# A change to a kernel

A Trainium2 kernel in raw Bass. Each change is traced through the code before it is run; then its result is given, and at the end why.

## The inputs

From the reference program:

~~~python
D_MODEL = 2048
BATCH = 1
SEQ = 256
DEPTH = 1
PLE_DIM = 256
MIX_WIDTH = D_MODEL
HG_KEY = 128
HG_VAL = 128
HG_WIDTH = MIX_WIDTH // 2
HG_HEADS = HG_WIDTH // HG_KEY
ATT_HEAD_DIM = 128
ATT_WIDTH = MIX_WIDTH - HG_WIDTH
ATT_HEADS = ATT_WIDTH // ATT_HEAD_DIM
DILATED_BRANCHES = ((128, 1), (512, 4), (2048, 16))
ATT_BLOCK = 128
CHUNK = 64
D_FF = 5632
CONV_WIDTH = 3
EPS = 1e-6
IN_SIZES = (HG_WIDTH, HG_WIDTH, HG_WIDTH, HG_WIDTH, ATT_WIDTH, ATT_WIDTH, ATT_WIDTH)
IN_COLS = sum(IN_SIZES)
Q_BLOCK = 128
MIX_WIDTH_2 = D_MODEL
DIFF_HEADS = 4
DIFF_QK_DIM = 128
DIFF_V_DIM = 2 * DIFF_QK_DIM
DIFF_WIDTH = DIFF_HEADS * DIFF_V_DIM
GMLP_CHUNK = 128
GMLP_GROUPS = 8
GMLP_GROUP_DIM = 128
GMLP_WIDTH = GMLP_GROUPS * GMLP_GROUP_DIM
IN_DIM = 3 * DIFF_HEADS * 2 * DIFF_QK_DIM // 2 * 2 // 2 * 1 + 0
IN_DIM = 2 * (DIFF_HEADS * 2 * DIFF_QK_DIM) + DIFF_WIDTH + 2 * GMLP_WIDTH
NUM_BUCKETS = 32
MAX_DISTANCE = 128
FFN_HIDDEN = ((8 * D_MODEL // 3 + 255) // 256) * 256
def setup_inputs(seed=0):
    out = dict(first_inputs(seed))
    for name, value in second_inputs(seed + 1).items():
        if name != "x":
            out[name + "_2"] = value
    return out
def setup_inputs(seed=0):
    import zlib
    import numpy as np
    out = dict(_drawn_inputs(seed))
    spreads = {}
    factors = {'conv_b': 2.922,
     'ffn_norm_g_2': 2.906,
     'lambda_q1_2': 5.532,
     'lambda_k2_2': 64.0,
     'subln_g_2': 3.622,
     'gmlp_ln_g_2': 5.632,
     'gmlp_ln_b_2': 23.254,
     'gmlp_b_2': 4.703}
    for name, (base, spread) in spreads.items():
        noise = np.random.default_rng([zlib.crc32(name.encode()), seed]).standard_normal(out[name].shape)
        drawn = base * np.exp(spread * noise) if base else spread * noise
        out[name] = __import__('jax').numpy.asarray(drawn.astype(out[name].dtype))
    for name, factor in factors.items():
        out[name] = (out[name] * factor).astype(out[name].dtype)
    return out
~~~

## The kernel

This version passes the check below. Parts that the changes do not touch are left out, as marked.

~~~python
from contextlib import ExitStack
import concourse.bass as bass
import numpy as np
from concourse import mybir
ALU = mybir.AluOpType
ACT = mybir.ActivationFunctionType
AX = mybir.AxisListType
F32 = mybir.dt.float32
F32R = mybir.dt.float32r
U32 = mybir.dt.uint32
P = 128
S = 256
D = 2048
KT = D // P
# ... lines 15 to 26 left out
PHASES = [("in1", 7, 8, 4), ("out1", 2, 8, 4), ("up", 11, 8, 4), ("down1", 1, 22, 11),
# ... lines 28 to 47 left out
    last = [None] * RAW
    for name, iters, body, per in PHASES:
# ... lines 50 to 63 left out
def two_blocks_program(nc: bass.Bass, t: dict, out: bass.AP):
    plan = stream_plan()
    ctx = ExitStack()
    with ctx:
        def sb(name, shape, dt=F32):
            return ctx.enter_context(nc.sbuf_tensor(name, shape, dt))
        sems = {}
        def sem(name):
            if name not in sems:
                sems[name] = ctx.enter_context(nc.semaphore(name))
            return sems[name]
        raw = [sb(f"raw{i}", [P, CH]) for i in range(RAW)]
        w_hi = [sb(f"w_hi{i}", [P, CH], F32R) for i in range(SPLIT)]
        w_lo = [sb(f"w_lo{i}", [P, CH], F32R) for i in range(SPLIT)]
        h = sb("h", [P, KT, S])
        with nc.sbuf_tensor("xa_work", [P, KT * 2 * S], F32) as xa_work:
            pass
        xa = sb("xa", [P, KT, 2 * S], F32R)
        with nc.sbuf_tensor("g_work", [P, FT * 2 * S], F32) as g_work:
            pass
        g = sb("g", [P, FT, 2 * S], F32R)
        cols = sb("cols", [P, 498])
        ident = sb("ident", [P, P])
        ones = sb("ones", [P, P])
        scale = sb("scale", [P, S])
        root = sb("root", [P, S])
        part = sb("part", [P, S])
        with nc.sbuf_tensor("ff", [P, 16, S], F32) as ff:
            pass
        ff_place = sb("ff_place", [P, 12, S])
        p_x = sb("p_x", [P, 2, 2 * S], F32R)
        ff_sum = [ff[:, 4 * i:4 * i + 4, :] for i in range(2)]
        ff_out = [ff[:, 4 * i + 8:4 * i + 12, :] for i in range(2)]
# ... lines 97 to 102 stand in the diff
        col = {}
        at = 0
        for rows in ROW_TILES:
# ... lines 106 to 108 left out
        def c_of(name, first, n):
            return cols[:, col[name] + first:col[name] + first + n]
        def gw(a, n):
            return g_work[:, a:a + n]
        def xw(a, n):
            return xa_work[:, a:a + n]
        def ffw(a, n):
            return ff[:, :, :].rearrange("p k t -> p (k t)")[:, a:a + n]
        def tiles(ap):
            return ap.rearrange("p (k t) -> p k t", t=S)
        def over_tokens(c, n):
            return c.rearrange("p (k o) -> p k o", o=1).broadcast_to([P, n, S])
# ... lines 121 to 136 left out
        x_in = gw(0, 4096)
        rows_in = gw(4096, 640).rearrange("p (r c) -> p r c", c=P)
        y1, y2 = gw(0, 4096), xw(4096, 4096)
        bias = gw(10240, 1024).rearrange("p (h k) -> p h k", h=4)
# ... lines 141 to 157 left out
        NPH = [name for name, *_ in PHASES]
# ... lines 159 to 161 left out
        def iterations(eng, ph, body, peel=0, unroll=False, tail=0):
            n = plan[ph]["iters"]
            if unroll or n - peel - tail < 2:
                for i in range(n):
                    body(i)
                return
            for i in range(peel):
                body(i)
            with eng.Fori(peel, n - tail) as i:
                body(i)
            for i in range(n - tail, n):
                body(i)
        def steps(by_iteration):
            return lambda i: by_iteration[i]() if isinstance(i, int) and i in by_iteration else None
        @block.sync
        def _(sp):
            def weight(w, k0, nk, c0, n):
                return w.rearrange("(k p) n -> p k n", p=P)[:, k0:k0 + nk, bass.ds(c0, n)]
            def load(ph, i, j, src):
# ... lines 181 to 186 left out
                sp.dma_start(raw[s][:, :].rearrange("p (k n) -> p k n", k=k), src).then_inc(sem(f"raw_landed{s}"), 16)
            def columns(ph, mats, width, kts=KT, at=None, order=None, peel=0, column=None, after=None):
                def body(i):
# ... lines 190 to 205 left out
            def x_part(q0, nq):
                for a in range(2):
                    sp.dma_start(x_in[:, a * D + 512 * q0:a * D + 512 * (q0 + nq)],
                                 t["x"][0, a * P:(a + 1) * P, 512 * q0:512 * (q0 + nq)]).then_inc(sem(f"x_landed{q0}"), 16)
# ... lines 210 to 225 left out
            def load_p(ph, src):
                def f():
                    sp.wait_ge(sem(f"{ph}_product"), plan[ph]["iters"])
                    sp.dma_start(p_in.rearrange("p (a d) -> p a d", a=2), src).then_inc(sem("p_landed"), 16)
# ... lines 230 to 237 left out
            for hd in range(4):
                skew = bass.AP(bias_dram.tensor, bias_dram.offset + hd * 512, [[1, P], [1, S]])
                sp.dma_start(bias[:, hd, :], skew).then_inc(sem("bias_landed"), 16)
# ... lines 241 to 243 left out
            columns("in2", [(t["w_in_2"][0], 0), (t["w_in_2"][0], 512)], 1024, peel=5,
                    column=lambda i: 1024 * IN2_ORDER[i])
            columns("out2", [(t["w_out_2"][0], 0), (t["w_out_2"][0], 512)], 1024, order=OUT_ORDER)
# ... lines 247 to 253 left out
            for a in range(2):
                sp.wait_ge(sem("out_rows"), 2 * a + 2)
                sp.wait_ge(sem("out_rows_too"), 2 * a + 2)
                sp.dma_start(out[0].rearrange("(a p) d -> p a d", p=P)[:, a, :],
                             gw(a * D, D)).then_inc(sem("out_stored"), 16)
            sp.wait_ge(sem("out_stored"), 32)
# ... lines 260 to 266 stand in the diff
        def bank(n, k=1):
            return ps[:, n:n + k, :].rearrange("p b c -> p (b c)")
        def read(ph):
# ... lines 270 to 280 left out
        def x_bank(q):
            return 4 + 2 * (q % 2)
# ... lines 283 to 285 left out
        def _(pool):
            n_pool = [0]
            def then(ins):
                n_pool[0] += 1
                ins.then_inc(sem("pool_order"), 1)
                pool.wait_ge(sem("pool_order"), n_pool[0])
# ... lines 292 to 294 left out
            pool.memset(ones[:, :], 1.0).then_inc(sem("const_ready"), 1)
            pool.memset(eps[:, :], EPS).then_inc(sem("const_ready"), 1)
# ... lines 297 to 321 left out
            for l in range(3, 8):
# ... lines 323 to 327 left out
                pool.tensor_tensor(e1, border, b1, ALU.subtract).then_inc(sem("level_rel"), 1)
                pool.tensor_tensor(e2, b2, border, ALU.subtract).then_inc(sem("level_rel"), 1)
            def feed_forward(ph):
                val = ff_out[1] if ph == "up" else ff_sum[1]
                prod = ff_sum[0]
                def body(i):
# ... lines 334 to 341 left out
                    pool.tensor_tensor(g[:, bass.ds(i * 4, 4), S:2 * S], prod[:, :, :],
                                       g[:, bass.ds(i * 4, 4), 0:S].bitcast(F32),
                                       ALU.subtract).then_inc(sem(f"{ph}_low"), 1)
# ... lines 345 to 359 left out
            pool.memset(bias[0:CHUNK, :, S - CHUNK:S], NEG).then_inc(sem("bias_masked"), 1)
# ... lines 361 to 363 left out
        def _(act):
            A = nc.scalar.activation
            def high(ph, i, j):
# ... lines 367 to 374 left out
                A(w_hi[j % SPLIT][:, :], raw[s][:, :], ACT.Copy).then_inc(sem("w_hi_ready"), 1)
            norms = [0]
            squared = [0]
            scaled = [0]
            def square(src):
                n = squared[0]
                if n >= 2:
                    act.wait_ge(sem("squares_summed"), n - 1)
                squared[0] += 1
                A(ff_sum[n % 2][:, :, :], src, ACT.Square).then_inc(sem("squared"), 1)
            def root_table():
                A(stat[:, 63:64], eps[:, 0:1], ACT.Sqrt).then_inc(sem("table_loaded"), 1)
            def roots():
                norms[0] += 1
                act.wait_ge(sem("token_sums"), norms[0])
                A(root[:, :], bank(7)[:, 0:S], ACT.Sqrt, bias=eps[:, 0:1], scale=1.0 / D).then_inc(sem("rooted"), 1)
            def high_part(x, q, src):
                A(x[:, 4 * q:4 * q + 4, 0:S], src, ACT.Copy).then_inc(sem("factor_high"), 1)
            def first(f):
                return lambda i: f() if isinstance(i, int) and i == 0 else None
            def stream(ph, at=None, peel=0, unroll=False, tail=0, started=False):
                at = at or {}
                last = ph == NPH[-1]
                def body(i):
                    for j in range(plan[ph]["body"]):
                        if not (last and i == plan[ph]["iters"] - 1 and j + SPLIT >= plan[ph]["body"]) \
                                and not (started and isinstance(i, int) and i == 0 and j == 0):
                            high(ph, i, j + SPLIT)
                        if j in at:
                            at[j](i)
                iterations(act, ph, body, peel=peel, unroll=last or unroll, tail=tail)
            for r, rows in enumerate(ROW_TILES):
                a = 0
                for name, n in rows:
                    src = t["conv_w"][0, int(name[-1])] if name[:-1] == "conv_w" else \
                        t[name] if name == "final_norm_g_2" else t[name][0]
                    act.dma_start(rows_in[a:a + n, r, :], src.rearrange("(n c) -> n c", c=P)).then_inc(sem("rows_landed"), 16)
                    a += n
            act.dma_start(rb_in[0:4, :], t["rel_bias_2"].rearrange("b h -> h b"),
                          allow_slow_non_contiguous=True).then_inc(sem("rb_landed"), 16)
            act.wait_ge(sem("const_ready"), 2)
            def x_copy(q):
# ... lines 417 to 439 stand in the diff
                act.wait_ge(sem("lam_sums"), 2)
                A(lam[:, 2:4], lam[:, 0:2], ACT.Exp).then_inc(sem("lam_exp"), 1)
            def gate_sigmoid():
                act.wait_ge(sem("in1_evacuated"), 4)
                A(z[:, 2048:4096], z[:, 2048:4096], ACT.Sigmoid).then_inc(sem("f_sigmoid"), 1)
            def query_silu():
# ... lines 446 to 452 left out
            def decay(l):
                act.wait_ge(sem("level_rel"), l + 1 if l < 3 else 2 * l - 1)
                A(e_ring[l % 2], e_ring[l % 2], ACT.Exp).then_inc(sem("level_decay"), 1)
            def values(n, dst):
                act.wait_ge(sem("v_transposed"), n)
                A(dst, bank(4, 4), ACT.Copy).then_inc(sem("v_tokens"), 1)
            def exponentials(n, rows):
                act.wait_ge(sem("att_max"), n)
                for k in range(8):
# ... lines 462 to 469 stand in the diff
                1: steps({5: gate_silu})})
            decay(3)
            values(2, gw(12288, 2048))
            def probabilities(first_row):
                act.wait_ge(sem("att_inverse"), 1)
                for n in range(first_row, first_row + 4):
                    row, c = (p1[:, n, :], 40 + n) if n < 8 else (p0[:, n - 8, :], 24 + n)
                    A(row, row, ACT.Copy, scale=stat[:, c:c + 1]).then_inc(sem("att_probs"), 1)
            for l in range(4, 8):
                decay(l)
                probabilities(4 * (l - 4))
            act.wait_ge(sem("att_transposed"), 1)
            A(pt_att[:, 1024:3072], bank(0, 4), ACT.Copy).then_inc(sem("att_probs_copied"), 1)
            act.wait_ge(sem("att_transposed"), 2)
            A(pt_att[:, 0:1024], bank(0, 2), ACT.Copy).then_inc(sem("att_probs_copied"), 1)
            act.wait_ge(sem("hg_out"), 1)
            A(hg_square, bank(4, 4), ACT.Square).then_inc(sem("hg_squared"), 1)
            act.wait_ge(sem("att_out"), 1)
            for n in range(2):
                high_part(xa, 2 + n, tiles(bank(2 * n, 2)))
            act.wait_ge(sem("hg_sums"), 1)
            A(stat[:, 48:64], bank(4)[:, 0:16], ACT.Sqrt, bias=eps[:, 0:1], scale=1.0 / P).then_inc(sem("hg_rooted"), 1)
# ... lines 492 to 510 left out
            for q in range(4):
# ... lines 512 to 514 left out
                last.then_inc(sem("factor_high"), 1)
# ... lines 516 to 520 left out
            def affine(ph, gr):
                def f(i):
                    act.wait_ge(sem(f"{ph}_summed{gr}"), i + 1)
                    for n in range(4):
                        c = i * 4 + (44 * gr + n)
                        A(ff_out[gr][:, n, :], ff_sum[gr][:, n, :], ACT.Identity,
                          bias=cols[:, bass.ds(c + col["conv_b"], 1)],
                          scale=cols[:, bass.ds(c + col["conv_w2"], 1)]).then_inc(sem(f"{ph}_tap{gr}"), 1)
# ... lines 529 to 535 left out
            def product_high(ph, i):
                act.wait_ge(sem(f"{ph}_product"), i + 1)
                A(g[:, bass.ds(i * 4, 4), 0:S] if not isinstance(i, int) else g[:, 4 * i:4 * i + 4, 0:S],
                  ff_sum[0][:, :, :], ACT.Copy).then_inc(sem(f"{ph}_high"), 1)
# ... lines 540 to 547 left out
            stream("up", {0: lambda i: (first(lambda: two_squares(0))(i), earlier_affine(i)), 1: first(lambda: two_squares(2)),
                          2: earlier_high("up"), 3: first(roots), 4: affine("up", 0), 5: gelu_gate},
                   peel=1, started=True)
            def embed(n):
                act.wait_ge(sem("p_transposed"), n)
                A(p_x[:, :, 0:S], tiles(bank(7)), ACT.Copy).then_inc(sem("p_high"), 1)
# ... lines 554 to 569 left out
            def gated(ph, next_ph):
# ... lines 571 to 575 left out
                def after(n):
                    act.wait_ge(sem(f"{ph}_added"), n + 1)
                    square(tiles(hf)[:, 4 * n:4 * n + 4, :])
                    if next_ph:
                        scaled[0] += 1
                        act.wait_ge(sem("factor_scaled"), scaled[0])
# ... lines 582 to 587 left out
            def masks_turned():
                act.wait_ge(sem("ws_transposed"), 1)
                A(gw(11264, 1024), bank(0, 2), ACT.Copy).then_inc(sem("ws_ready"), 1)
                act.wait_ge(sem("bias_flipped"), 1)
                A(gw(10240, 1024), bank(2, 2), ACT.Copy).then_inc(sem("bias_flipped"), 1)
# ... lines 593 to 595 left out
            def value_squares():
                act.wait_ge(sem("vg_centered"), 1)
                for n in range(2):
                    A(ff_out[n][:, :, :], tiles(gw(8192 + 1024 * n, 1024)), ACT.Square).then_inc(sem("vg_squared"), 1)
            def value_root():
                act.wait_ge(sem("vg_sums"), 2)
                A(part[:, :], bank(0)[:, 0:S], ACT.Sqrt, bias=eps[:, 0:1], scale=1.0 / 1024).then_inc(sem("vg_rooted"), 1)
            def gate_tokens():
                act.wait_ge(sem("vn_transposed"), 1)
                A(gw(8192, 2048), bank(0, 4), ACT.Copy).then_inc(sem("vn_tokens"), 1)
            def map_exponentials(n, rows):
                act.wait_ge(sem("diff_max"), n)
                for k in range(8):
                    c = k + (8 if n == 1 else 0)
                    A(rows[:, k, :], rows[:, k, :], ACT.Exp, bias=stat[:, c:c + 1]).then_inc(sem("diff_exp"), 1)
            def diff_values():
                act.wait_ge(sem("v2_transposed"), 1)
                A(xw(4608, 2048), bank(0, 4), ACT.Copy).then_inc(sem("v2_tokens"), 1)
# ... lines 614 to 616 left out
            def map_copies():
                act.wait_ge(sem("diff_transposed"), 1)
                A(xw(3072, 1536), bank(0, 3), ACT.Copy).then_inc(sem("diff_probs_copied"), 1)
# ... lines 620 to 632 left out
            for n in range(2):
                A(ff_sum[n][:, :, :], tiles(bank(2 * n, 2)), ACT.Square).then_inc(sem("diff_squared"), 1)
            act.wait_ge(sem("diff_sums"), 1)
            A(stat[:, 48:56], bank(4)[:, 0:8], ACT.Sqrt, bias=eps[:, 0:1], scale=1.0 / 256).then_inc(sem("diff_rooted"), 1)
# ... lines 637 to 640 left out
            def added(ph, next_ph, per, stats, n0=0, more=None):
                def after(n):
                    if stats:
# ... lines 644 to 646 left out
                        act.wait_ge(sem("factor_scaled"), scaled[0])
# ... lines 648 to 670 left out
            A(stat[:, 48:50], bank(7)[:, 0:2], ACT.Sqrt, bias=eps[:, 0:1], scale=1.0 / D).then_inc(sem("rooted"), 1)
            act.wait_ge(sem("out_scale_ready"), 1)
            for a in range(2):
                for q in range(2):
                    act.wait_ge(sem("y_transposed"), 7 if a == 0 else 8)
                    b = 4 * a + q
                    A(gw(512 * b, 512), bank(b), ACT.Copy, scale=stat[:, 50 + a:51 + a]).then_inc(sem("out_rows"), 1)
        @block.tensor
        def _(pe):
            mm = nc.tensor.matmul
            norms = [0]
            def rms_sum(ph):
# ... lines 683 to 686 left out
                mm(bank(7)[:, 0:S], ones[:, :], part[:, :], start=True, stop=True).then_inc(sem("token_sums"), 1)
            def transpose_p(ph, n):
                pe.wait_ge(sem("p_landed"), 16 * n)
                pe.wait_ge(sem("banks_read"), plan[ph]["group"])
                for k in range(2):
                    for a in range(2):
# ... lines 693 to 699 stand in the diff
                def body(i):
                    for j in range(pl["body"]):
                        gr, q = divmod(j, per)
                        if norm and isinstance(i, int) and i == 0 and j == norm:
                            rms_sum(ph)
                        if p_no and j == 6:
                            transpose_p(ph, p_no)
                        if p_no and j == per:
# ... lines 708 to 719 stand in the diff
                            pe.wait_ge(sem(name), base + q + 1)
                        pe.wait_ge(sem("w_lo_ready"), chunk_no(ph, i, j) + 1)
                        hi = w_hi[j % SPLIT][:, :].rearrange("p (k n) -> p k n", k=4)
                        lo = w_lo[j % SPLIT][:, :].rearrange("p (k n) -> p k n", k=4)
# ... lines 724 to 729 stand in the diff
                                mm(ps[:, 4 * gr + n, :], hi[:, k, w], x[:, xk, :],
                                   start=(q == 0 and k == 0), stop=False)
# ... lines 732 to 738 stand in the diff
                    hi = w_hi[j][:, :].rearrange("p (k n) -> p k n", k=2)
                    lo = w_lo[j][:, :].rearrange("p (k n) -> p k n", k=2)
                    for n8 in range(8):
                        if n8 % 4 == 0:
                            pe.wait_ge(sem("banks_read"), plan[ph]["group"] + 2 * j + n8 // 4 - 1)
                        for k in range(2):
                            w = slice(n8 * P, (n8 + 1) * P)
                            mm(ps[:, n8, 0:S], hi[:, k, w], p_x[:, k, 0:S], start=(k == 0), stop=False)
                            mm(ps[:, n8, 0:S], hi[:, k, w], p_x[:, k, S:2 * S], start=False, stop=False)
                            last = mm(ps[:, n8, 0:S], lo[:, k, w], p_x[:, k, 0:S], start=False, stop=(k == 1))
                        if n8 == 3:
                            last.then_inc(sem("embed_half"), 1)
                    last.then_inc(sem("chunks_multiplied"), 1)
            pe.wait_ge(sem("ident_ready"), 1)
            def turn_x(q):
# ... lines 754 to 765 stand in the diff
            for r, rows in enumerate(ROW_TILES):
                n = sum(k for _, k in rows)
                last = nc.tensor.transpose(bank(3)[:, at:at + n], rows_in[0:n, r, :], ident[0:n, 0:n])
                at += n
            last.then_inc(sem("cols_transposed"), 1)
            turn_x(1)
            pe.wait_ge(sem("const_ready"), 2)
            def transpose_values(src):
                for n in range(16):
                    last = nc.tensor.transpose(bank(4, 4)[:, n * P:(n + 1) * P], gw(src + n * P, P), ident[:, :])
# ... lines 776 to 779 left out
            def last_queries(zq, zk, b, done):
                for n in range(HH):
                    last = mm(bank(b, 4)[:, n * S:(n + 1) * S], gw(zq + n * S + P, P), gw(zk + n * S, S), start=True, stop=True)
                last.then_inc(sem(done), 1)
            def first_queries(zq, zk, b, done):
                for n in range(HH):
                    last = mm(bank(b, 2)[:, n * P:(n + 1) * P], gw(zq + n * S, P), gw(zk + n * S, P), start=True, stop=True)
# ... lines 787 to 790 left out
            def level(l):
                x = x_ring[l % 2]
                for n in range(16 if l else 8):
# ... lines 794 to 800 left out
                    last = mm(dst, a, b, start=True, stop=True)
                last.then_inc(sem("level_done"), 1)
            def early_first():
                pe.wait_ge(sem("banks_read"), 13)
# ... lines 805 to 811 stand in the diff
            for l in range(1, 9):
                if l < 8:
                    pe.wait_ge(sem("level_factors"), l + 1)
# ... lines 815 to 824 left out
            for n in range(16):
                last = nc.tensor.transpose(bank(0, 4)[:, n * P:(n + 1) * P], p1[:, n % 8, n // 8 * P:(n // 8 + 1) * P],
                                           ident[:, :])
# ... lines 828 to 858 left out
            pe.wait_ge(sem("factor_ready"), FACTOR["out1"] + 2)
# ... lines 860 to 883 left out
            def mean_sum():
                pe.wait_ge(sem("banks_read"), G + 2)
                pe.wait_ge(sem("vg_tiles_summed"), 1)
                mm(bank(4)[:, 0:S], ones[:, :], part[:, :], start=True, stop=True).then_inc(sem("vg_sums"), 1)
            def variance_sum():
                pe.wait_ge(sem("banks_read"), G + 3)
                pe.wait_ge(sem("vg_tiles_summed"), 2)
                mm(bank(0)[:, 0:S], ones[:, :], part[:, :], start=True, stop=True).then_inc(sem("vg_sums"), 1)
# ... lines 892 to 914 left out
            def transpose_maps():
                pe.wait_ge(sem("v2_tokens"), 1)
                pe.wait_ge(sem("diff_probs"), 1)
                for n in range(12):
                    hd = n % 4
                    src = d0[:, 2 * hd, :] if n < 4 else d1[:, 2 * hd, (n // 4 - 1) * P:(n // 4) * P]
# ... lines 921 to 982 left out
        def _(dve):
            V = nc.vector
            n_order = [0]
            def then(ins):
                n_order[0] += 1
                ins.then_inc(sem("dve_order"), 1)
                dve.wait_ge(sem("dve_order"), n_order[0])
            def low(ph, i, j):
                pl = plan[ph]
                if j >= pl["body"]:
                    i, j = i + 1, j - pl["body"]
                dve.wait_ge(sem("w_hi_ready"), chunk_no(ph, i, j) + 1)
                V.tensor_tensor(w_lo[j % SPLIT][:, :], raw[j % RAW][:, :], w_hi[j % SPLIT][:, :].bitcast(F32),
                                ALU.subtract).then_inc(sem("w_lo_ready"), 1)
            norms = [0]
            highs = [0]
            summed = [0]
            def sum_squares():
                n = summed[0]
                summed[0] += 1
                dve.wait_ge(sem("squared"), n + 1)
                src = ff_sum[n % 2][:, :, :].rearrange("p k t -> p t k")
                if n % 4 == 0:
                    V.tensor_reduce(part[:, :], src, AX.X, ALU.add).then_inc(sem("squares_summed"), 1)
                else:
                    then(V.tensor_reduce(root[:, :], src, AX.X, ALU.add))
                    V.tensor_tensor(part[:, :], part[:, :], root[:, :], ALU.add).then_inc(sem("squares_summed"), 1)
                dve.wait_ge(sem("squares_summed"), n + 1)
            def reciprocal_root():
                norms[0] += 1
                dve.wait_ge(sem("rooted"), norms[0])
                V.reciprocal(scale[:, :], root[:, :]).then_inc(sem("scale_ready"), 1)
                dve.wait_ge(sem("scale_ready"), norms[0])
            def low_part(x, q, src):
                highs[0] += 1
                dve.wait_ge(sem("factor_high"), highs[0])
                V.tensor_tensor(x[:, 4 * q:4 * q + 4, S:2 * S], src, x[:, 4 * q:4 * q + 4, 0:S].bitcast(F32),
                                ALU.subtract).then_inc(sem("factor_ready"), 1)
            def apply_gain(gain, q, dst):
                V.tensor_tensor(dst, tiles(hf)[:, 4 * q:4 * q + 4, :], over_tokens(c_of(gain, 4 * q, 4), 4),
                                ALU.mult).then_inc(sem("factor_scaled"), 1)
            def first(f):
                return lambda i: f() if isinstance(i, int) and i == 0 else None
            def stream(ph, evac=None, peel=0, at=None, unroll=False, tail=0, started=False, before=None):
                pl = plan[ph]
                last = ph == NPH[-1]
                per = pl["per"]
                at = at or {}
                def first_evac(i, j):
                    return ph in ("down1", "down2") and i == pl["iters"] - 1 and j == pl["body"] - 1
                def skipped(i, j):
# ... lines 1034 to 1045 stand in the diff
                        if evac and j % per == per - 1:
                            dve.wait_ge(sem("chunks_multiplied"), chunk_no(ph, i, j) + 1)
                            evac(i, j // per)
                            if first_evac(i, j):
                                low(ph, i, j + SPLIT)
                iterations(dve, ph, body, peel=peel, unroll=last or unroll, tail=tail)
            def sum_halves(gr, dst):
                return V.tensor_reduce(dst, halves(gr).rearrange("p b (a t) -> p b t a", a=2), AX.X, ALU.add)
            def slab(ap, i, gr):
                if isinstance(i, int):
# ... lines 1056 to 1058 left out
            e4 = ident[:, :].rearrange("p (a r) -> p r a", r=4)
            e16 = ident[:, :].rearrange("p (a r) -> p r a", r=16)
# ... lines 1061 to 1064 left out
            V.tensor_tensor(modulo.rearrange("p (a r) -> p a r", r=4), modulo.rearrange("p (a r) -> p a r", r=4),
                            stat[:, 0:4].rearrange("p (o r) -> p o r", o=1).broadcast_to([P, 32, 4]),
                            ALU.add).then_inc(sem("modulo_ready"), 1)
# ... lines 1068 to 1093 stand in the diff
                    then(V.tensor_tensor(lam_in[:, n * S:n * S + P], lam_in[:, n * S:n * S + P],
                                         lam_in[:, n * S + P:n * S + S], ALU.mult))
                    V.tensor_reduce(lam[:, n:n + 1], lam_in[:, n * S:n * S + P], AX.X, ALU.add).then_inc(sem("lam_sums"), 1)
                dve.wait_ge(sem("lam_sums"), 2)
                dve.wait_ge(sem("bias_stored"), 16)
            def lower_bounds():
                dve.wait_ge(sem("lb_exp"), 1)
                then(V.reciprocal(lb[:, 16:24], lb[:, 8:16]))
                then(V.tensor_tensor(lb[:, 8:16], lb[:, 8:16], lb[:, 16:24], ALU.mult))
                then(V.tensor_tensor(lb[:, 0:8], lb[:, 8:16], lb[:, 8:16], ALU.subtract))
                then(V.tensor_scalar(lb[:, 24:32], lb[:, 0:8], -1.0, 1.0, ALU.mult, ALU.add))
            def evac_scaled(ph):
                def f(i, gr):
# ... lines 1107 to 1109 left out
                    if ph == "in2" and isinstance(i, int) and i == 0 and gr == 0:
                        reciprocal_root()
                    dve.wait_ge(sem("banks_read"), n)
                    V.tensor_tensor(dst, dst, over_tiles(scale[:, :], 4), ALU.mult).then_inc(sem(f"{ph}_evacuated"), 1)
# ... lines 1114 to 1122 left out
            def split_gate():
                dve.wait_ge(sem("f_ready"), 8)
                V.tensor_scalar(e_ring[0], zf, LOG_SPLIT, None, ALU.max).then_inc(sem("f_split"), 1)
                V.tensor_scalar(e_ring[1], zf, 1.0 / LOG_SPLIT, 1.0, ALU.mult, ALU.min).then_inc(sem("f_split"), 1)
            def keys():
                V.tensor_scalar(hg_k, zf, -1.0, 1.0, ALU.mult, ALU.add).then_inc(sem("keys_ready"), 1)
# ... lines 1129 to 1131 left out
            def scan():
# ... lines 1133 to 1138 left out
            def relative(l):
                view, m = pair(l)
                d1_, d2_ = view(e_ring[l % 2])
                b1, b2 = view(zf)
                n = 2048 // (2 * m)
                dve.wait_ge(sem("scanned"), 8)
                if l >= 2:
                    dve.wait_ge(sem("level_factors"), l - 1)
                if m == P:
                    four = lambda ap: ap.rearrange("p (n c t) -> p n c t", c=4, t=CHUNK)
                    bq, dq = four(zf), four(e_ring[l % 2])
                    end = lambda c: bq[:, :, c, CHUNK - 1:CHUNK].broadcast_to([P, HH, CHUNK])
                    V.tensor_tensor(dq[:, :, 0, :], end(0), bq[:, :, 0, :], ALU.subtract)
                    V.tensor_tensor(dq[:, :, 1, :], end(1), bq[:, :, 1, :], ALU.subtract)
                    V.tensor_copy(dq[:, :, 2, :], bq[:, :, 2, :])
                    then(V.tensor_tensor(dq[:, :, 3, :], end(2), bq[:, :, 3, :], ALU.add))
                    V.tensor_tensor(dq[:, :, 0, :], dq[:, :, 0, :], end(1), ALU.add).then_inc(sem("level_rel"), 1)
                    return
                ref = b1[:, :, m - 1:m].broadcast_to([P, n, m])
                V.tensor_tensor(d1_, ref, b1, ALU.subtract)
                if m == CHUNK:
                    V.tensor_copy(d2_, b2).then_inc(sem("level_rel"), 1)
                else:
                    V.tensor_tensor(d2_, b2, ref, ALU.subtract).then_inc(sem("level_rel"), 1)
            def factors(l):
# ... lines 1164 to 1174 left out
                V.tensor_tensor(x2, e2, q2, ALU.mult).then_inc(sem("level_factors"), 1)
            def merge(l):
# ... lines 1177 to 1182 left out
                src = bank(level_bank(l), 4).rearrange("p (n t) -> p n t", t=P)
                if l == 1:
                    V.tensor_tensor(scores, src, mask, ALU.mult).then_inc(sem("level_merged"), 1)
                else:
                    V.copy_predicated(scores, mask.bitcast(U32), src).then_inc(sem("level_merged"), 1)
            def attended():
                then(V.tensor_scalar(union, count, 1.0, -1.0, ALU.min, ALU.add))
                then(V.tensor_scalar(union, union, -NEG, None, ALU.mult))
            def wide(row, w):
                return row[:, S - w:S].rearrange("p (o k) -> p o k", o=1).broadcast_to([P, 8, w])
            def masked(n, rows, b, w):
                dve.wait_ge(sem("att_scores"), n)
                V.scalar_tensor_tensor(rows, bank(b, w // 64).rearrange("p (n k) -> p n k", k=w), ATT_SCALE, wide(union, w),
                                       ALU.mult, ALU.add).then_inc(sem("att_masked"), 1)
# ... lines 1197 to 1199 left out
            def counted(n, rows, w, c):
                dve.wait_ge(sem("att_exp"), 8 * n)
                then(V.tensor_tensor(rows, rows, wide(count, w), ALU.mult))
                then(V.tensor_reduce(stat[:, c:c + 8], rows, AX.X, ALU.add))
            def begin_levels():
                counted(2, p0, P, 16)
                V.reciprocal(stat[:, 32:48], stat[:, 16:32]).then_inc(sem("att_inverse"), 1)
                dve.wait_ge(sem("chunks_multiplied"), plan["out1"]["chunk"])
# ... lines 1208 to 1216 stand in the diff
                7: steps({6: begin_levels})},
                before={
                2: steps({6: lambda: masked(1, p1, 4, S)}),
# ... lines 1220 to 1227 left out
            low("in1", 6, 8)
            low("in1", 6, 9)
            dve.wait_ge(sem("hg_squared"), 1)
            dve.wait_ge(sem("g_silu"), 1)
            V.tensor_tensor(z[:, 0:2048], z[:, 6144:8192], bank(4, 4), ALU.mult).then_inc(sem("hg_gated"), 1)
            dve.wait_ge(sem("hg_gated"), 1)
            then(V.tensor_tensor(tiles(z[:, 0:2048]), tiles(z[:, 0:2048]), over_tokens(c_of("hgrn_norm", 0, 8), 8), ALU.mult))
# ... lines 1235 to 1244 left out
            V.tensor_tensor(z[:, 0:2048], z[:, 0:2048], bank(4, 4), ALU.mult).then_inc(sem("hg_scaled"), 1)
            dve.wait_ge(sem("hg_scaled"), 1)
            for q in range(2):
                low_part(xa, q, tiles(gw(1024 * q, 1024)))
# ... lines 1249 to 1252 left out
            def add_normed(q, y, no):
                dve.wait_ge(sem("y_gained"), 4 * no + q + 1)
                yq = tiles(y)[:, 4 * q:4 * q + 4, :]
                then(V.tensor_tensor(yq, yq, over_tiles(scale[:, :], 4), ALU.mult))
                hq = tiles(hf)[:, 4 * q:4 * q + 4, :]
                V.tensor_tensor(hq, hq, yq, ALU.add).then_inc(sem("h_ready"), 1)
            def squares_and_gain(y, n, gain):
                sum_squares()
                yq = tiles(y)[:, 4 * n:4 * n + 4, :]
                V.tensor_tensor(yq, yq, over_tokens(c_of(gain, 4 * n, 4), 4), ALU.mult).then_inc(sem("y_gained"), 1)
            stream("out1", evac_plain(y1), unroll=True, started=True,
                   at={1: lambda i: squares_and_gain(y1, 2 * i - 1, "ln_mix_post") if i else None,
# ... lines 1265 to 1282 stand in the diff
                    low("up", 0, SPLIT)
            def summed_up(ph, i, gr):
                if gr == 0 and not (isinstance(i, int) and i == 0):
                    dve.wait_ge(sem(f"{ph}_low"), i)
                sum_halves(gr, ff_sum[gr][:, :, :]).then_inc(sem("banks_read"), 1)
                if ph == "up" and isinstance(i, int) and i == 0 and gr == 0:
                    reciprocal_root()
                dve.wait_ge(sem("banks_read"), i * 2 + (plan[ph]["group"] + gr + 1))
                V.tensor_tensor(ff_sum[gr][:, :, :], ff_sum[gr][:, :, :], over_tiles(scale[:, :], 4), ALU.mult)\
                    .then_inc(sem(f"{ph}_summed{gr}"), 1)
            def convolve(i, gr):
                dve.wait_ge(sem(f"up_summed{gr}"), i + 1)
                for tap in (1, 2):
                    for n in range(4):
# ... lines 1297 to 1301 left out
                        V.scalar_tensor_tensor(ff_out[gr][:, n, tap:S], ff_sum[gr][:, n, 0:S - tap], cols[:, bass.ds(c, 1)],
                                               ff_out[gr][:, n, tap:S], ALU.mult, ALU.add).then_inc(sem(f"up_conv{gr}"), 1)
# ... lines 1304 to 1347 left out
            def gated(ph, next_ph):
# ... lines 1349 to 1362 left out
                def final_gain(n):
                    V.tensor_tensor(tiles(gw(14336 + 1024 * n, 1024)), tiles(hf)[:, 4 * n:4 * n + 4, :],
                                    over_tokens(c_of("final_norm_g_2", 4 * n, 4), 4), ALU.mult).then_inc(sem("y_ready"), 1)
# ... lines 1366 to 1384 left out
            def sum_tiles(n, src):
                dve.wait_ge(sem("vg_gelu" if n == 1 else "vg_squared"), n)
                V.tensor_reduce(part[:, :], src.rearrange("p k t -> p t k"), AX.X, ALU.add).then_inc(sem("vg_tiles_summed"), 1)
            def center():
                dve.wait_ge(sem("vg_sums"), 1)
                V.tensor_scalar(root[:, :], bank(4)[:, 0:S], 1.0 / 1024, None, ALU.mult).then_inc(sem("vg_mean"), 1)
                dve.wait_ge(sem("vg_mean"), 1)
                V.tensor_tensor(tiles(vg), tiles(vg), over_tiles(root[:, :], 8), ALU.subtract).then_inc(sem("vg_centered"), 1)
# ... lines 1393 to 1397 left out
            def gain_and_shift():
                for n in range(8):
                    V.tensor_scalar(tiles(vg)[:, n, :], tiles(vg)[:, n, :], c_of("gmlp_ln_g_2", n, 1), c_of("gmlp_ln_b_2", n, 1),
                                    ALU.mult, ALU.add).then_inc(sem("vn_ready"), 1)
# ... lines 1402 to 1409 left out
            def masked_maps(n, rows, b, w):
                dve.wait_ge(sem("diff_scores"), n)
                dve.wait_ge(sem("bias_masked"), 1)
                src = bank(b, w // 64).rearrange("p (h m k) -> p h m k", m=2, k=w)
# ... lines 1414 to 1449 left out
            V.tensor_tensor(gw(2048, 2048), gw(6144, 2048), gw(8192, 2048), ALU.mult).then_inc(sem("mixed2_ready"), 1)
# ... lines 1451 to 1456 left out
            for m in range(2):
                V.tensor_scalar(od[:, :, m, :], four(bank(0, 4))[:, :, m, :], c_of("subln_g_2", m, 1), 1.0 - LAM_INIT,
                                ALU.mult, ALU.mult).then_inc(sem("diff_gained"), 1)
# ... lines 1460 to 1501 left out
            V.reciprocal(stat[:, 50:52], stat[:, 48:50]).then_inc(sem("out_scale_ready"), 1)
# ... lines 1503 to 1529 left out
~~~

## The check

Each version is built for the chip and then run in the instruction-level simulator with its race detector on. The run must end, and the outputs must be finite and agree with the reference within bounds. A version can fail by a data race, a semaphore race, a deadlock, NaN or inf, wrong values, a read of memory that it has not written, or a refusal by the build. The simulator fills memory that was never written with NaN and refuses most reads of bytes that still belong to an earlier tile.

## Change 1, to the kernel above

~~~diff
--- before.py
+++ after.py
@@ -97,6 +97,7 @@
         eps = sb("eps", [P, 1])
         stat = sb("stat", [P, 64])
         lam = sb("lam", [P, 8])
+        tok = sb("tok", [P, 6])
         lb = sb("lb", [P, 4 * HH])
         ps = ctx.enter_context(nc.psum_tensor("ps", [P, 8, 512], F32))
         bias_dram = nc.dram_tensor("bias_rows", (4, 512), F32, kind="Internal").ap()
@@ -260,7 +261,6 @@
         ATT_SCALE = float(P) ** -0.5
         hf = h[:, :, :].rearrange("p k t -> p (k t)")
         g_high = g[:, FT - KT:FT, :]
-        scaled_x = gw(12288, 4096)
         FACTORS = {"in1": ("ln_mix_pre", xa), "out1": (None, xa), "up": ("ln_ffn_pre", xa), "pg1": (None, xa),
                    "in2": ("attn_norm_g_2", g_high), "out2": (None, g_high), "glu": ("ffn_norm_g_2", xa), "pg2": (None, xa)}
         FACTOR = {ph: 4 * n for n, ph in enumerate(FACTORS)}
@@ -417,23 +417,32 @@
                 act.wait_ge(sem("x_transposed"), q + 1)
                 A(hf[:, q * 1024:(q + 1) * 1024], bank(x_bank(q), 2), ACT.Copy).then_inc(sem("h_quads"), 1)
             def x_high(q):
-                scaled[0] += 1
-                act.wait_ge(sem("factor_scaled"), scaled[0])
-                high_part(xa, q, tiles(scaled_x)[:, 4 * q:4 * q + 4, :])
+                act.wait_ge(sem("x_transposed"), q + 1)
+                act.wait_ge(sem("cols_ready"), 1)
+                for k in range(4):
+                    last = A(xa[:, 4 * q + k, 0:S], bank(x_bank(q), 2)[:, k * S:(k + 1) * S], ACT.Copy,
+                             scale=c_of("ln_mix_pre", 4 * q + k, 1))
+                last.then_inc(sem("factor_high"), 1)
+            def x_square(a):
+                for q in range(3):
+                    act.wait_ge(sem(f"x_landed{q}"), 32)
+                A(ffw(a * D, D), x_in[:, a * D:(a + 1) * D], ACT.Square, accum_out=tok[:, a:a + 1]).then_inc(sem("x_squared"), 1)
+            def x_roots():
+                act.wait_ge(sem("x_squared"), 2)
+                A(tok[:, 2:4], tok[:, 0:2], ACT.Sqrt, bias=eps[:, 0:1], scale=1.0 / D).then_inc(sem("x_rooted"), 1)
             high("in1", 0, 0)
             x_high(0)
             x_copy(0)
             high("in1", 0, 1)
             x_high(1)
             x_copy(1)
-            x_high(2)
-            x_copy(2)
-            x_high(3)
-            x_copy(3)
-            def first_squares():
-                for q in range(4):
-                    act.wait_ge(sem("h_quads"), q + 1)
-                    square(tiles(hf)[:, 4 * q:4 * q + 4, :])
+            x_square(0)
+            def x_second_half():
+                for q in (2, 3):
+                    x_high(q)
+                    x_copy(q)
+                x_square(1)
+                x_roots()
             def parameters():
                 act.wait_ge(sem("lb_centered"), 1)
                 A(lb[:, 8:16], lb[:, 0:8], ACT.Exp).then_inc(sem("lb_exp"), 1)
@@ -462,8 +471,8 @@
                     c = k + (8 if n == 1 else 0)
                     A(rows[:, k, :], rows[:, k, :], ACT.Exp, bias=stat[:, c:c + 1]).then_inc(sem("att_exp"), 1)
             stream("in1", peel=1, tail=4, at={
-                0: steps({0: first_squares, 3: gate_sigmoid}),
-                2: steps({0: roots, 3: query_silu, 4: lambda: decay(0), 5: lambda: values(1, gw(4096, 2048))}),
+                0: steps({0: x_second_half, 3: gate_sigmoid}),
+                2: steps({3: query_silu, 4: lambda: decay(0), 5: lambda: values(1, gw(4096, 2048))}),
                 4: steps({3: lambda: gate_log(0), 4: lambda: decay(1)}),
                 5: steps({0: parameters, 3: lambda: gate_log(1), 6: lambda: (exponentials(1, p1), exponentials(2, p0))}),
                 6: steps({4: lambda: decay(2)}),
@@ -693,7 +702,7 @@
                         last = nc.tensor.transpose(bank(7)[:, k * S + a * P:k * S + (a + 1) * P],
                                                    p_in[:, a * S + k * P:a * S + (k + 1) * P], ident[:, :])
                 last.then_inc(sem("p_transposed"), 1)
-            def stream(ph, x, ready=None, norm=False, p_no=0, order=None, at=None, tail=0):
+            def stream(ph, x, ready=None, norm=False, p_no=0, order=None, at=None, tail=0, peel=0):
                 pl = plan[ph]
                 per = pl["per"]
                 name, base = ready
@@ -708,12 +717,9 @@
                             pe.wait_ge(sem("p_ready"), p_no)
                         if at and j in at:
                             at[j](i)
-                        if ph == NPH[0] and isinstance(i, int) and i == 0 and j in (1, 2):
-                            turn_x(j + 1)
                         if q == 0 and ph == NPH[0] and isinstance(i, int) and i == 0:
-                            pe.wait_ge(sem("cols_ready"), 1)
                             if gr:
-                                pe.wait_ge(sem("h_quads"), 4)
+                                pe.wait_ge(sem("x_scale"), 1)
                         elif q == 0:
                             pe.wait_ge(sem("banks_read"), pl["group"] + i * 2 + (gr - 1))
                         if gr == 0:
@@ -724,6 +730,10 @@
                         for n in range(4):
                             if norm and isinstance(i, int) and i == 0 and j == per and n == 3:
                                 pe.wait_ge(sem("rooted"), norms[0])
+                            if ph == NPH[0] and isinstance(i, int) and i == 0 and (j, n) in ((0, 2), (1, 0)):
+                                turn_x(2 + j)
+                            if ph == NPH[0] and isinstance(i, int) and i == 0 and (j, n) == (3, 2):
+                                spread_x_scale()
                             for k in range(4):
                                 w = slice(n * P, (n + 1) * P)
                                 xk = 4 * (order[q] if order else q) + k
@@ -732,7 +742,7 @@
                                 last = mm(ps[:, 4 * gr + n, 0:S], lo[:, k, w], x[:, xk, 0:S],
                                           start=False, stop=(q == per - 1 and k == 3))
                         last.then_inc(sem("chunks_multiplied"), 1)
-                iterations(pe, ph, body, peel=1 if norm else 0, tail=tail)
+                iterations(pe, ph, body, peel=1 if norm else peel, tail=tail)
             def embedding(ph):
                 for j in range(2):
                     pe.wait_ge(sem("w_lo_ready"), chunk_no(ph, 0, j) + 1)
@@ -754,12 +764,18 @@
                 pe.wait_ge(sem(f"x_landed{min(q, 2)}"), 32)
                 if q >= 2:
                     pe.wait_ge(sem("h_quads"), q - 1)
-                    pe.wait_ge(sem("factor_scaled"), q - 1)
+                    pe.wait_ge(sem("factor_ready"), q - 1)
                 for k in range(4):
                     for a in range(2):
                         last = nc.tensor.transpose(bank(x_bank(q), 2)[:, k * S + a * P:k * S + (a + 1) * P],
                                                    x_in[:, a * D + (4 * q + k) * P:a * D + (4 * q + k + 1) * P], ident[:, :])
                 last.then_inc(sem("x_transposed"), 1)
+            def spread_x_scale():
+                pe.wait_ge(sem("h_quads"), 4)
+                pe.wait_ge(sem("x_diagonal"), 1)
+                for a in range(2):
+                    last = mm(bank(4)[:, a * P:(a + 1) * P], ones[:, :], part[:, a * P:(a + 1) * P], start=True, stop=True)
+                last.then_inc(sem("x_spread"), 1)
             turn_x(0)
             pe.wait_ge(sem("rows_landed"), 16 * sum(len(r) for r in ROW_TILES))
             at = 0
@@ -805,7 +821,7 @@
                 first_queries(8192, 10240, 0, "att_scores")
                 pe.wait_ge(sem("level_factors"), 1)
                 level(0)
-            stream("in1", xa, ("factor_ready", 0), norm=3, tail=2, at={
+            stream("in1", xa, ("factor_ready", 0), peel=1, tail=2, at={
                 2: steps({5: early_values, 6: early_last}),
                 4: steps({5: lambda: pe.wait_ge(sem("v_tokens"), 1), 6: lambda: pe.wait_ge(sem("att_masked"), 1)}),
                 6: steps({6: early_first})})
@@ -1034,12 +1050,14 @@
                     late = {"in1": 2, "in2": 2, "out1": 1, "down1b": 1}.get(ph, 0)
                     return isinstance(i, int) and (i == pl["iters"] - 1 and j >= pl["body"] - late
                                                    or started and i == 0 and j == 0)
+                def begun(i, j):
+                    return ph == "in1" and isinstance(i, int) and i == 0 and j < 2
                 def body(i):
                     for j in range(pl["body"]):
                         if before and j in before:
                             before[j](i)
                         if not (last and i == pl["iters"] - 1 and j + SPLIT >= pl["body"]):
-                            if not first_evac(i, j) and not skipped(i, j):
+                            if not first_evac(i, j) and not skipped(i, j) and not begun(i, j):
                                 low(ph, i, j + SPLIT)
                         if j in at:
                             at[j](i)
@@ -1068,26 +1086,34 @@
             dve.wait_ge(sem("cols_transposed"), 1)
             V.tensor_copy(cols[:, :], bank(3)[:, 0:498]).then_inc(sem("cols_ready"), 1)
             dve.wait_ge(sem("cols_ready"), 1)
-            def x_scaled(q):
-                dve.wait_ge(sem("x_transposed"), q + 1)
-                V.tensor_tensor(tiles(scaled_x)[:, 4 * q:4 * q + 4, :], tiles(bank(x_bank(q), 2)),
-                                over_tokens(c_of("ln_mix_pre", 4 * q, 4), 4), ALU.mult).then_inc(sem("factor_scaled"), 1)
+            def gained_low(q, src, gain):
+                highs[0] += 1
+                dve.wait_ge(sem("factor_high"), highs[0])
+                for k in range(4):
+                    last = V.scalar_tensor_tensor(xa[:, 4 * q + k, S:2 * S], src[:, k, :], c_of(gain, 4 * q + k, 1),
+                                                  xa[:, 4 * q + k, 0:S].bitcast(F32), ALU.mult, ALU.subtract)
+                last.then_inc(sem("factor_ready"), 1)
             def x_low(q):
-                low_part(xa, q, tiles(scaled_x)[:, 4 * q:4 * q + 4, :])
-            x_scaled(0)
+                gained_low(q, tiles(bank(x_bank(q), 2)), "ln_mix_pre")
             low("in1", 0, 0)
             x_low(0)
-            x_scaled(1)
             x_low(1)
             low("in1", 0, 1)
-            x_scaled(2)
+            low("in1", 0, 2)
             x_low(2)
-            x_scaled(3)
+            low("in1", 0, 3)
             x_low(3)
             V.tensor_tensor(lb[:, 0:8], c_of("lb_logits", 0, 8), c_of("lb_logits", 0, 8), ALU.subtract).then_inc(sem("lb_centered"), 1)
-            def first_sums():
-                for q in range(4):
-                    sum_squares()
+            def x_diagonal():
+                dve.wait_ge(sem("x_rooted"), 1)
+                then(V.reciprocal(tok[:, 4:6], tok[:, 2:4]))
+                for a in range(2):
+                    last = V.tensor_scalar(part[:, a * P:(a + 1) * P], ident[:, :], tok[:, 4 + a:5 + a], None, ALU.mult)
+                last.then_inc(sem("x_diagonal"), 1)
+            def x_scale():
+                dve.wait_ge(sem("x_spread"), 1)
+                V.tensor_copy(scale[:, :], bank(4)[:, 0:S]).then_inc(sem("x_scale"), 1)
+                dve.wait_ge(sem("x_scale"), 1)
             def lambda_sums():
                 dve.wait_ge(sem("lam_landed"), 64)
                 for n in range(2):
@@ -1208,9 +1234,9 @@
                 merge(0)
                 factors(1)
             stream("in1", evac_scaled("in1"), peel=1, tail=4, at={
-                0: steps({0: first_sums, 4: scan, 5: attended}),
+                0: steps({0: x_diagonal, 4: scan, 5: attended}),
                 1: steps({3: forget_gate, 4: lambda: relative(0)}),
-                2: steps({0: reciprocal_root, 3: split_gate, 4: lambda: relative(1)}),
+                2: steps({0: x_scale, 3: split_gate, 4: lambda: relative(1)}),
                 4: steps({0: lambda_sums, 3: keys, 4: lambda: factors(0), 6: lambda: maxima(1, p1, 8)}),
                 5: steps({4: lambda: relative(2)}),
                 6: steps({0: lower_bounds, 3: log_sum}),
@@ -1265,18 +1291,11 @@
                        5: lambda i: squares_and_gain(y1, 2 * i, "ln_mix_post")})
             squares_and_gain(y1, 3, "ln_mix_post")
             reciprocal_root()
-            def gained_low(q):
-                highs[0] += 1
-                dve.wait_ge(sem("factor_high"), highs[0])
-                for k in range(4 * q, 4 * q + 4):
-                    last = V.scalar_tensor_tensor(xa[:, k, S:2 * S], h[:, k, :], c_of("ln_ffn_pre", k, 1),
-                                                  xa[:, k, 0:S].bitcast(F32), ALU.mult, ALU.subtract)
-                last.then_inc(sem("factor_ready"), 1)
             add_normed(0, y1, 0)
             for q in range(4):
                 if q < 3:
                     add_normed(q + 1, y1, 0)
-                gained_low(q)
+                gained_low(q, h[:, 4 * q:4 * q + 4, :], "ln_ffn_pre")
                 if q == 0:
                     low("out1", 1, 9)
                 if q == 2:
~~~

### Trace

1. Hunks in order.
- A new SBUF tile `tok` [P, 6]; the name `scaled_x` (gw(12288,4096)) is removed.
- ACT: `x_high` reads PSUM banks through `x_bank(q)` with a gain scale. `x_square`, `x_roots` and `x_second_half` are added, using `ffw`, `tok`, `x_squared` and `x_rooted`. `first_squares` and the in1 `roots` are removed.
- PE: `peel` parameter; `turn_x(2)` and `turn_x(3)` move inside chunks 0 and 1; the `cols_ready` wait is dropped; `spread_x_scale` is added in chunk 3 (bank 4, `x_spread`); group 1 waits `x_scale`; `turn_x` waits `factor_ready`; in1 loses `norm=3`.
- DVE: `begun` skips two lows; `gained_low` is generalised; `x_scaled` and `first_sums` are removed; `x_diagonal` and `x_scale` are added (`part`, `scale`).
- The later local `gained_low` is replaced by the shared one for `ln_ffn_pre`.

2. Bookkeeping of weight chunks. in1 has 8 chunks per iteration and per=4. `low("in1", 6, 8)` and `(6, 9)` with late=2 give SPLIT=2. DVE issues lows 0,1,2,3 before the stream. `begun` skips j=0 and j=1, which would have been lows 2 and 3. At j=2 the stream issues low 4. No chunk is skipped or doubled, so `w_lo_ready` counts stay exact. `body(0)` is an int call on DVE and ACT (peel=1) and now on PE through `peel=1`, where norm=3 gave the same peel.

3. Does the startup deadlock?
- ACT: high 0, x_high(0), x_copy(0), high 1, x_high(1), x_copy(1), x_square(0), then at j=0 high 2, x_high(2), x_copy(2), x_high(3), x_copy(3), x_square(1), x_roots; high 3 at j=1.
- PE chunk 0 needs factor_ready 1 and w_lo_ready 1. Before n=2, `turn_x(2)` needs h_quads 1 and factor_ready 1, both produced without chunk 0. Chunk 0 ends, so high 2 can refill slot 0.
- PE chunk 1 needs factor_ready 2; `turn_x(3)` at n=0 needs h_quads 2 and factor_ready 2. No cycle.
- DVE low 2 follows high 2, then x_low(2) follows x_high(2), giving factor_ready 3 for chunk 2. DVE low 3 needs w_hi_ready 4, which ACT gives after x_second_half. That function needs x_transposed 3 and 4 and x_landed, and nothing from DVE. x_low(3) then gives factor_ready 4 for chunk 3.
- PE at (3,2) waits h_quads 4 and x_diagonal 1. DVE reaches x_diagonal at j=0 straight after x_low(3), with x_rooted from ACT.
- DVE at j=2 does low 4 (chunk 2 done) and then waits x_spread. PE posts it within chunk 3, whose w_lo is already there. PE chunk 4 waits x_scale 1 and w_lo_ready 5, both posted. The chain closes.

4. PSUM overwrites. x_bank gives 4,6,4,6, each two banks wide.
- `turn_x(2)` overwrites banks 4-5. ACT's last read is x_copy(0), covered by h_quads 1. DVE's last read is x_low(0), covered by factor_ready 1.
- `turn_x(3)` has the same cover with value 2.
- The spread writes bank 4 after h_quads 4 and after chunk 3's factor_ready 4, so all four quarters have been read. Chunk 4 opens banks 4-7 after `x_scale`, posted by the DVE copy of bank 4.
- Open accumulation groups are in banks 0-3, so a start flag in banks 4-7 clears none of their bits. The second half of the spread clears bank 4's bits but not the first half's data, as the Trainium skill states on its PSUM page.

5. Does dropping the PE wait on `cols_ready` expose bank 3? Chunk 0 writes bank 3 at n=3. DVE copies bank 3 to cols, waits `cols_ready`, and only later posts factor_ready 1. PE waits that value before chunk 0, so the copy is finished.

6. Do ACT and DVE now touch one bank together? Formerly x_scaled(q) finished before ACT passed `factor_scaled`, so x_copy(q) came after DVE's bank read. Now x_high(q) posts `factor_high`, and ACT starts x_copy(q) on banks 4-5 (or 6-7) while DVE's `gained_low` may read the same banks. Nothing orders these two for q = 0 to 2. Both are reads, so no stale or torn value follows from memory order. The Trainium skill's page "PSUM — Partial Sum Buffer" says that ScalarE-read with VectorE-read on one bank and quadrant still collides on silicon. Whether the simulator's detector reports two reads is not shown by any printed line. This stays open as a real hardware hazard and the main risk.

7. Values. `x_square(a)` sums x² along 2048 columns for token a*128+p. Its waits `x_landed0..2` at 32 match the landings `turn_x` uses. tok[:,2:4] = sqrt(sum/D + eps), after `x_squared` 2. DVE takes the reciprocal under `then`. `part` becomes diag(scale) per half, and ones.T @ diag puts scale[t] on every partition, columns a*128 onward, the layout `scale` had. The root is over raw x, as before. High is x*gain rounded to F32R by ACT with a per-partition scale; low is x*gain - high. Gain column 4q+k belongs to the same tile. This is the former split.

8. New names before their first read. tok[:,0:2] is written by both accumulators, tok[:,2:4] by Sqrt, tok[:,4:6] by reciprocal. `ones` is ready: PE waits const_ready 2 before the stream. `ident` feeds DVE as an SBUF operand, and its creation precedes the DVE uses of `e4`. ACT waits `cols_ready` before the scale operand. Operand types are ordinary; each engine reads PSUM legally, with one PSUM tensor input in the DVE op.

9. Counter shifts from the removed block. PE `rms_sum`, ACT `roots` and DVE `reciprocal_root` each lose one call, so token_sums, rooted and scale_ready shift together with their Python counters. `squared` and `summed` both lose 4, which keeps the parity of ff_sum and the n % 4 start. `scaled[0]` and `factor_scaled` both lose 4. factor_high and factor_ready still advance 4 in in1, so FACTOR holds. A final wait on `rooted` at line 1501 is left out; printed uses are relative.

10. Does the out1 `square` lose an order? Its first two calls now skip the squares_summed wait. Formerly that wait named values 3 and 4, reached in in1's first iteration, so it ordered no later use of ff.

11. Does x_square damage ff? It writes all 4096 columns, while first_squares wrote only 0-2047. Columns 2048-4095 may hold other setup data, but the placement lines 121-136 and 141-157 are left out, so no overlap can be shown. Later DVE writers follow x_rooted. `part` is next written long after x_spread, and `scale` is only read by evacuations after its DVE wait.

12. `gained_low(q, h[:, 4q:4q+4, :], "ln_ffn_pre")` reads src[:, k] = h[:, 4q+k], the old operand; same destination and semaphore.

13. Weighing. No certain fault stands. The riskiest new access is DVE's PSUM read in `x_low` against `turn_x` reuse, closed by `pe.wait_ge(sem("factor_ready"), q - 1)`. The remaining risks are the unordered read pair of step 6 and the unseen tenants of ff's upper half. The forecast is that the version passes, with a bank conflict or data race as the likeliest alternative.

Verdict before the run: it passes the check (chance of passing: 66 in 100).

### Result

The version failed with a data race.

~~~text
PsumBankConflict: PSUM bank conflict (core 0): DVE READ(ps) and the earlier Activation READ(ps) both use PSUM bank 4, partitions 0-31, and nothing orders them: the earlier instruction is Activation instruction #23 and engine DVE is only synchronized with Activation instructions through #22.
Prior Instruction I-1005 : ACT Activation wait:S[x_transposed]>=1 out=[dt.float32@h_set:[[4096, 128], [1, 1024]]] in=[dt.float32@ps_set+2048:[[4096, 128], [1, 1024]], 0, 1, 0] func=ActivationFunctionType.Copy  update:S[h_quads]++1
Current Instruction I-11514 : DVE TensorScalarPtr wait:S[factor_high]>=1 out=[dt.float32r@xa_set+256:[[8192, 128], [1, 256]]] in=[dt.float32@ps_set+2048:[[4096, 128], [1, 256]], dt.float32@cols_set:[[498, 128], [1, 1]], dt.float32@xa_set:[[8192, 128], [1, 256]]] op0=AluOpType.mult reverse0=False op1=AluOpType.subtract reverse1=False apply_transpose=False is_tensor_scalar_addr=False is_scalar_tensor_tensor=True is_tensor_tensor_scan=False negate_second_output=False 
~~~

## Trying a fix

Step 6 found this fault. Activation instruction #23 is `x_copy(0)`, reading bank 4 and posting `h_quads`; DVE's instruction is `x_low(0)`, covered only through #22, the last gain copy of `x_high(0)`. Each `x_low(q)` must wait for `h_quads` at q + 1.

~~~diff
--- before.py
+++ after.py
@@ -1095,4 +1095,5 @@
                 last.then_inc(sem("factor_ready"), 1)
             def x_low(q):
+                dve.wait_ge(sem("h_quads"), q + 1)
                 gained_low(q, tiles(bank(x_bank(q), 2)), "ln_mix_pre")
             low("in1", 0, 0)
~~~

The wait puts every `x_low(q)` after `x_copy(q)`, for all four quarters. In the other direction, `x_high(2)` and `x_high(3)` already follow the earlier DVE reads through `factor_ready`, `turn_x` and `x_transposed`. No cycle arises, because `x_copy(q)` directly follows `x_high(q)` and needs nothing from `x_low(q)`. No count changes. The remaining risk is a hidden fault, chiefly an unseen tenant of the upper half of `ff` that `x_square(1)` overwrites. Chance of passing: 76 in 100.

The patched version passed the check.

The run confirms that the unordered pair is gone and that no second fault showed; the patched version was not run on a chip. The patch cures the fault. It gives up the overlap of `x_low(q)` with `x_copy(q)`, while DVE still reads PSUM. "must wait" is too strong: for q = 0 to 2, `x_copy(q)` waiting on `factor_ready` at q + 1 would also order the pair. For q = 3 that wait alone would deadlock: `x_low(3)` follows `low("in1", 0, 3)`, which needs `w_hi_ready` 4, and ACT posts that only after `x_second_half`, which holds `x_copy(3)`. DVE running `x_low(3)` before that low would avoid this.

## Why change 1 failed

The rule decides the case: two engines may not touch one PSUM bank and quadrant at once, reads against reads included. The message applies it and the Trainium skill's PSUM page states it. Before the change, ACT waited on `factor_scaled` in `x_high`, so DVE had left the bank, and `x_low` read `scaled_x` in SBUF. On a chip, overlapping reads would raise `PSUM_COLLISION`, status 1004, with mostly wrong data.

The trace in hindsight. Step 6 stated "Nothing orders these two" and then left the matter open, saying no printed line shows whether the detector reports two reads. Step 13 put a pass first, and the verdict gave it 66. Its "No certain fault stands" is false, since the pair of step 6 is one. The check covers races and the rule counts reads against reads, so the pair deserved to be the forecast. Step 6's remark that "no stale or torn value follows from memory order" gives no safety, since colliding readers mostly get wrong data.

Step 13 called the `turn_x` reuse the riskiest access, although its `factor_ready` wait closes it.

Step 3 says that `x_second_half` needs "nothing from DVE". That is false: its `x_high` waits on `cols_ready`, which DVE posts, and `turn_x` waits on DVE's `factor_ready` before it posts `x_transposed` 3 and 4. DVE posts these before it needs `w_hi_ready` 4, so no deadlock follows.

Step 11 left the upper half of `ff` as an open risk. The patched version leaves `x_square` untouched and passes, so it raised no fault in the simulator.

To carry over. When a change adds or moves an access to PSUM, for example from an SBUF copy back to a bank, list every other engine that reads or writes that bank in the same quadrant and find the wait, or the chain of waits, that orders each pair, two reads included. A semaphore posted by an engine's earlier instruction does not cover its next read of the bank.
